# A change to a kernel

A Trainium2 kernel in raw Bass. Each change is traced through the code before it is run; then its result is given, and at the end why.

## The inputs

From the reference program:

~~~python
D_MODEL = 1024
BATCH = 1
SEQ = 256
DEPTH = 4
GRID_W = 64
CTX_LEN = 256
N_MIXERS = 3
EPS = 1e-6
NEG_INF = -1e30
ROPE_BASE = 10000.0
ADA_STD = 0.02
A_HEADS = 16
A_KV_HEADS = 4
A_HEAD_DIM = 64
A_WINDOW = 128
A_BLOCK = 128
A_WIDTH = A_HEADS * A_HEAD_DIM
A_KV_WIDTH = A_KV_HEADS * A_HEAD_DIM
A_IN = 2 * A_WIDTH + 2 * A_KV_WIDTH
B_HEADS = 8
B_NOPE = 128
B_ROPE = 64
B_VDIM = 128
B_Q_RANK = 256
B_KV_RANK = 128
B_BLOCK = 128
B_WIDTH = B_HEADS * B_VDIM
B_IN = B_Q_RANK + B_KV_RANK + B_ROPE + B_WIDTH
C_HEADS = 4
C_QK_DIM = 128
C_V_DIM = 256
C_QK_WIDTH = C_HEADS * C_QK_DIM
C_WIDTH = C_HEADS * C_V_DIM
C_CONV = 5
C_CHUNK = 128
C_IN = 2 * C_QK_WIDTH + 3 * C_WIDTH + 4 * C_HEADS
F_BIAS = 3.0
DEPTH_2 = 1
HEAD_DIM = 64
NSA_HEADS = 8
NSA_KV_GROUPS = 2
SWA_HEADS = 8
SWA_KV_GROUPS = 2
FOX_HEADS = 8
MIX_WIDTH = 8 * HEAD_DIM
N_BRANCH = 3
Q_BLOCK = 128
CMP_LEN = 32
CMP_STRIDE = 16
CMP_HIDDEN = 256
SLC_LEN = 64
SLC_TOPK = 8
NSA_WINDOW = 256
SWA_WINDOW = 128
def setup_inputs(seed=0):
    out = dict(first_inputs(seed))
    for name, value in second_inputs(seed + 1).items():
        if name != "x":
            out[name + "_2"] = value
    return out
def setup_inputs(seed=0):
    import zlib
    import numpy as np
    out = dict(_drawn_inputs(seed))
    spreads = {}
    factors = {'l0_sink': 8.0,
     'l1_g_qa': 3.462,
     'l3_sink': 8.0,
     'norm_mix_2': 3.319,
     'qk_gain_2': 5.247,
     'cmp_pos_2': 4.487,
     'sinks_2': 22.164,
     'conv_b_2': 6.197,
     'norm_ffn_2': 4.503}
    for name, (base, spread) in spreads.items():
        noise = np.random.default_rng([zlib.crc32(name.encode()), seed]).standard_normal(out[name].shape)
        drawn = base * np.exp(spread * noise) if base else spread * noise
        out[name] = jnp.asarray(drawn.astype(out[name].dtype))
    for name, factor in factors.items():
        out[name] = (out[name] * factor).astype(out[name].dtype)
    return out
~~~

## The kernel

This version passes the check below. Parts that the changes do not touch are left out, as marked.

~~~python
from contextlib import ExitStack
import numpy as np
import concourse.bass as bass
from concourse import mybir
F32 = mybir.dt.float32
ALU = mybir.AluOpType
ACT = mybir.ActivationFunctionType
AX_X = mybir.AxisListType.X
P = 128
D = 1024
DC = D // P
SEQ = 256
LT = SEQ // P
TILES = 2 * LT
HALF = 512
STRIP = 32
BLOCK = DC * HALF
# ... lines 18 to 20 left out
PAIRS = 3
QUAD_TURN, QUAD_OUT = 2, 3
SLOTS = 8
# ... lines 24 to 29 left out
C_HEADS, C_QK, C_V, C_TAPS = 4, 128, 256, 5
HEADS2, DIM2 = 8, 64
N_CMP, CMP_LEN, CMP_STRIDE, CMP_HID = 15, 32, 16, 256
FF = 2816
FFC = FF // P
FIRST_ORDER = [0, 2, 1, 4, 3, 6, 5, 7]
BUCKETS = 32
BRANCH_ORDER = (1, 2, 0)
BEFORE_BRANCHES = 5
SC_PARTS = 8
HEADS_TURNED = (12, 14, 18)
P_ORDER = [(0, 0), (1, 0), (0, 1), (1, 1)] + [(b, t) for b in range(2, 7) for t in range(2)]
EARLY = 4
START_BANKS = [0, 1, 2, 3, 0, 1, 0, 1] + [4, 5, 6, 7, 2, 3, 0, 1]
TURNED_EARLY = 6
LATE_MODULATION = {6: 8, 8: 9, 14: 10, 16: 11}
EPS = 1e-6
NEG = -1e30
# ... lines 48 to 59 stand in the diff
    for layer, kind in enumerate(KINDS):
        if kind == "window":
            names = ("q0", "ada 4", "q1", "ada 5", "kv", "z0") if layer == 0 else ("q0", "q1", "kv", "z0")
            blocks += [(f"{layer} {n}", BLOCK) for n in names]
            blocks += [(f"{layer + (what == 'ada')} {what}{'' if what == 'z' else ' '}{i}", BLOCK) for what, i in BESIDE_BLOCKS[layer]]
        elif kind == "latent":
            blocks += [(f"{layer} down", BLOCK), (f"{layer} z0", BLOCK), (f"{layer} z1", BLOCK),
                       (f"{layer} uq", 2 * B_HEADS * (B_NOPE + B_ROPE)),
                       (f"{layer} ukv", B_HEADS * (B_NOPE + B_V))]
        else:
            blocks += [(f"{layer} v0", BLOCK), (f"{layer} gates", DC * 16)]
            blocks += [(f"{layer} {n}", BLOCK) for n in ("qk0", "qk1", "v1", "o0", "o1", "z0", "z1")]
        if kind != "window":
            blocks += [(f"{layer + 1} ada {i}", BLOCK) for i in range(EARLY)]
        if layer + 1 < len(KINDS):
            blocks += [(f"{layer} out0", BLOCK), (f"{layer + 1} ada 4", BLOCK), (f"{layer} out1", BLOCK), (f"{layer + 1} ada 5", BLOCK)]
        else:
            blocks += [(f"{layer} out0", BLOCK), (f"{layer} out1", BLOCK)]
    blocks += [(f"s p{i}", BLOCK) for i in range(6)] + [("s small", DC * 32), ("s p6", BLOCK)]
    blocks += [("s m0", BLOCK), ("s cmp_k", BLOCK), ("s cmp_v", BLOCK), ("s m1", BLOCK), ("s cmp_w2", 4 * DIM2)]
    blocks += [(f"s m{i}", BLOCK) for i in range(2, 6)]
    blocks += [(f"s branch{i}", BLOCK) for i in BRANCH_ORDER] + [("s out0", BLOCK), ("s out1", BLOCK)]
# ... lines 82 to 85 left out
BLOCK_AT = {name: i for i, (name, _) in enumerate(BLOCKS)}
# ... lines 87 to 92 left out
def branch_items():
    merge = lambda j, a=0, b=DC: [("m", (j, k), 0.87) for k in range(a, b)]
    items = [("cum", 0, 1.1), ("hid", 0, 1.9), ("cumT", 0, 1.2), ("hid", 1, 1.9), ("hidT", 0, 0.3)] + merge(2)
    items += [("hidT", 1, 0.3), ("cmp begin", 0, 0.0)] + merge(3, 0, 4) + [("cmp", 0, 1.0)] + merge(3, 4)
    items += merge(4) + [("cmpT", 0, 0.2)]
    items += merge(5)
    for k in range(DC):
# ... lines 100 to 105 left out
BRANCH_AT, BRANCH_END, _spent = [[] for _ in range(BRANCH_STEPS)], {}, 0.0
_items = branch_items()
_total = sum(_c for _, _, _c in _items)
for _name, _k, _c in _items:
    _step = BRANCH_STEPS - 1 if (_name, _k) == ("br", 7) else int(BRANCH_STEPS * _spent / _total)
    BRANCH_AT[_step].append((_name, _k))
    if _name not in ("m", "sc") or _k[1] == (DC - 1 if _name == "m" else SC_PARTS - 1):
# ... lines 113 to 115 left out
def group_stages():
    va = lambda n: ("va" * n)[:n]
    out = []
    for layer, kind in enumerate(KINDS):
        last = layer == len(KINDS) - 1
        q_tiles = LT if last else TILES
        if layer == 0:
            out += [("0 ada", "v" * 2 * EARLY), ("0 hT", va(DC))]
# ... lines 124 to 126 left out
        if kind == "window":
            owners = "".join("v" if what in ("q rope", "k rope") else "a" for what, _ in WINDOW_QKV)
            if layer:
                out += [(f"{layer} qkv", owners[0])] + last_turn + [(f"{layer} qkv", owners[1]), last_gate, (f"{layer} qkv", owners[2:])]
            else:
                for at, o in enumerate(owners):
                    out += [(f"0 ada{LATE_MODULATION[at]}", "v")] if at in LATE_MODULATION else []
# ... lines 134 to 136 left out
            for what, i, _ in BESIDE[layer]:
                out += [(f"{layer} z{i}", "v")] if what == "z" else [(f"{layer + 1} ada{2 * i}", "v"), (f"{layer + 1} ada{2 * i + 1}", "v")]
# ... lines 139 to 147 left out
        if kind != "window":
            out += [(f"{layer + 1} ada{i}", "v") for i in range(2 * EARLY)]
        if kind == "latent":
            out += [(f"{layer} oT", va(DC))]
        if kind == "mlstm":
            out += [(f"{layer} oT", va(6)), (f"{layer} y0", "vv"), (f"{layer} oT", "va"), (f"{layer} y0", "vv")]
        else:
            out += [(f"{layer} y0", "v" * q_tiles)]
# ... lines 156 to 166 left out
            ("s zT", "va"), ("s p", "a"), ("s qkT", va(BEFORE_BRANCHES)), ("s m0", "a"), ("s qkT", va(10)[BEFORE_BRANCHES:]), ("s m", "a")]
    owners = {"cum": "v", "hid": "a", "cumT": "v", "hidT": "a", "cmp begin": "v", "cmpT": "v", "sc": "v", "pT": "va", "m": "a", "br": "v"}
    for name, k, _ in branch_items():
        if name == "cmp" or (name in ("m", "sc") and k[1]):
            continue
        stage = "s branch" if name == "br" else "s cmp" if name == "cmp begin" else f"s {name}"
        out += [(stage, owners[name][(k if name == "pT" else 0) % len(owners[name])])]
    out += [("s branch", "v" * 3), ("s yT", "va"), ("s branch", "v"), ("s out", "v"), ("s yT", "va"), ("s out", "vv"), ("s h2T", "va"),
            ("s out", "v"), ("s h2T", "va"), ("s ff", "v" * FFC)]
    return out
STAGES = {}
OWNERS = ""
GROUP_STAGE = []
for _stage, _owners in group_stages():
    STAGES.setdefault(_stage, []).extend(range(len(OWNERS), len(OWNERS) + len(_owners)))
    GROUP_STAGE += [_stage] * len(_owners)
    OWNERS += _owners
BESIDE_STAGES = [f"{_l + (_w == 'ada')} {_w}{_j}" for _l, _steps in BESIDE.items() for _w, _i, _ in _steps
# ... lines 185 to 191 stand in the diff
    if _stage == "2 quads":
        BANK_OF.append(_last)
        BEFORE.append(None)
        continue
    BANK_OF.append(START_BANKS[_g] if _g < len(START_BANKS) else (_last + 1) % (2 if _g in BESIDE_GROUPS else BANKS))
    BEFORE.append(_holder.get(BANK_OF[-1]))
    _holder[BANK_OF[-1]] = _g
V_UPTO = [0]
for _o in OWNERS:
    V_UPTO.append(V_UPTO[-1] + (_o == "v"))
QUAD_HEAD = (0, 2, 8, 10)
Z_CHUNKS = [h // 2 + 2 * e for h in QUAD_HEAD for e in range(2)]
SLOT_OF = [Z_CHUNKS.index(c) for c in range(DC)]
Q_ORDER = [4 * (2 * (c // 4) + half) + c % 4 for c in range(8) for half in range(2)]
PAIRED = [c + 4 * half for c in range(4) for half in range(2)]
VECTORS = {}
_at = 0
for _n, _k in ([(f"{i} {n}", k) for i in range(len(KINDS)) for n, k in (("g_pre", 8), ("g_post", 8), ("b_ada", 24))]
# ... lines 210 to 219 left out
def build(nc, dram, out):
    with ExitStack() as ctx:
        def sbuf(name, shape):
            return ctx.enter_context(nc.sbuf_tensor(name, shape, F32))
        sems = {}
        def flag(name):
            if name not in sems:
                sems[name] = ctx.enter_context(nc.semaphore(name.replace(" ", "_")))
            return sems[name]
        ring = sbuf("ring", [P, RING, BLOCK])
# ... lines 230 to 237 left out
        cond = sbuf("cond_sb", [P, DC, 2])
# ... lines 239 to 241 left out
        cond_strip = sbuf("cond_strip", [P, DC, STRIP])
# ... lines 243 to 253 left out
        X, XN, HT, QT, KT, V, Z, R = (region(i) for i in range(8))
# ... lines 255 to 258 left out
        hT, qT, kT = feats(HT), feats(QT), feats(KT)
# ... lines 260 to 280 left out
        oT = feats(R)
        neg_top, floor = logf, gsum
        gate_logits, small_logits = probs_t[0:16, 1, :], probs_t[:, 1, 0:SEQ]
        hT2 = HT[:, 0:2048].rearrange("p (c t) -> p c t", c=DC)
# ... lines 285 to 322 left out
        bank = [ctx.enter_context(nc.psum_tensor(f"bank{i}", [P, HALF], F32)) for i in range(8)]
        score_bank, turned_bank = [bank[4], bank[5]], [bank[3], bank[6]]
        o_bank = [bank[2], bank[7]]
        ff_banks = [bank[4], bank[5], bank[6], bank[7]]
# ... lines 327 to 330 left out
        made, saved_v, saved_a = flag("made"), flag("saved_by_vector"), flag("saved_by_scalar")
# ... lines 332 to 338 left out
        w_out, w_saved = flag("w_out"), flag("w_saved")
# ... lines 340 to 345 left out
        def wait_saved(eng, stage, upto_group=None):
            groups = groups_of(stage)
            by_v, by_a = saved_counts(groups[-1 if upto_group is None else upto_group - 1] + 1)
# ... lines 349 to 354 left out
        def rows(t):
            return slice(t * P, (t + 1) * P)
        attention = {}
        window, first_pair, n_pairs = {}, {}, 0
        for layer in (0, 3):
# ... lines 360 to 372 left out
        for t in range(TILES):
            lat = t < LT
            keys = slice(0, 2 * SEQ) if lat else slice(SEQ, 2 * SEQ)
            for h in range(B_HEADS):
                at, cols = slice(64 * (h % 2), 64 * (h % 2) + 64), slice(B_V * h, B_V * (h + 1))
                units.append(dict(
# ... lines 379 to 381 left out
                    values=[v[:, s, cols] for s in range(0 if lat else LT, TILES)],
# ... lines 383 to 385 left out
        for kind in ("sliding", "forget", "selected"):
            for t in (1, 0):
                n = P * (t + 1)
                for q in range(2):
                    for part in ("selected", "window") if kind == "selected" else (kind,):
                        i = ("selected", "window", "sliding", "forget").index(part)
                        values = []
# ... lines 393 to 405 left out
                        branch_quads.append(dict(
                            part=part, t=t, first=part != "window", last=part != "selected",
                            values=[[w for w in values if w[3] == half] for half in range(2)],
# ... lines 409 to 430 left out
        def part_bank(b, i):
            return bank[4 + (7 * b + i) % 4]
# ... lines 433 to 443 left out
        for layer, kind in enumerate(KINDS):
# ... lines 445 to 462 left out
        def modulation_group(layer, i):
            if layer or i >= 2 * EARLY:
                return STAGES[f"{layer} ada{i}"][0]
            return STAGES["0 ada"][FIRST_ORDER.index(i)]
        def z_group(layer, i):
            return STAGES[f"{layer} z{i}"][0] if KINDS[layer] == "window" else STAGES[f"{layer} z"][i]
        def y_groups(layer):
            return groups_of(f"{layer} y0") + groups_of(f"{layer} y1")
# ... lines 471 to 473 left out
        def beside(layer):
            products, turns, tanhs, z_saves, ada_saves, step = {}, {}, {}, {}, {}, 0
            for what, i, per_step in BESIDE[layer]:
                for at in range(0, DC, per_step):
# ... lines 478 to 486 left out
        for layer in range(len(KINDS)):
            z_before[layer], y_before[layer] = tanhs_before, total
            total += 2 * (LT if layer == 3 else TILES)
            tanhs_before += DC
# ... lines 491 to 511 left out
        def _(pe):
            mm = nc.tensor.matmul
            def begin(g):
                assert g == groups_begun[0], (g, groups_begun, GROUP_STAGE[g])
                groups_begun[0] += 1
                return free_bank(g)
            def free_bank(g):
# ... lines 519 to 524 left out
                return bank[BANK_OF[g]]
            def weights(name):
                i = BLOCK_AT[name]
                pe.wait_ge(weights_in[i % RING], 16 * (i // RING + 1))
                return ring[:, i % RING, :]
            def project(g, pairs, out=None, stop_inc=True):
                ps = begin(g)
                dst = ps[0:pairs[0][0].shape[1], 0:pairs[0][1].shape[1]]
                for k, (a, b) in enumerate(pairs):
                    last = mm(dst, a, b, start=(k == 0), stop=(k == len(pairs) - 1))
                return last.then_inc(made, 1)
            def weights_done():
                block_free_at.append(groups_begun[0])
            def turn_group(g, sources):
                ps = begin(g)
                at = 0
                for src in sources:
                    k, m = src.shape
                    last = nc.tensor.transpose(ps[0:m, at:at + k], src, ident[0:k, 0:k])
                    at += k
                last.then_inc(made, 1)
            def by_chunk(w, width, a, b):
                return lambda k: w[:, k * width + a:k * width + b]
            def token_major(groups, name, src, tiles, chunks=DC, width=HALF, a=0, b=HALF):
                w = by_chunk(weights(name), width, a, b)
                for g, t in zip(groups, tiles):
                    last = project(g, [(src[:, k, rows(t)], w(k)) for k in range(chunks)])
                return last
            def feature_major(groups, w, src, firsts, width=HALF, chunks=DC, n=2 * SEQ):
                for g, a in zip(groups, firsts):
                    last = project(g, [(w[:, k * width + a:k * width + a + P], src[:, k, 0:n]) for k in range(chunks)])
                return last
            def modulation_products(layer, i, chunks):
                g = modulation_group(layer, 2 * i)
                if chunks[0] == 0:
                    begin(g)
                w = ring[:, 0, :] if (layer, i) == (0, 0) else weights(f"{layer} ada {i}")
                for k in chunks:
                    if (layer, i) == (0, 0) and k % (DC // 2) == 0:
                        pe.wait_ge(flag("first_half_in") if k == 0 else weights_in[0], 16)
                    strip = slice(STRIP * (k % 4), STRIP * (k % 4 + 1))
                    last = mm(bank[BANK_OF[g]][strip, :], cond_strip[:, k, :], w[:, k * HALF:(k + 1) * HALF],
                              start=(k < 4), stop=(k >= 4), tile_position=(0, strip.start))
                if chunks[-1] == DC - 1:
                    last.then_inc(made, 1)
                    weights_done()
            def modulation_turn(layer, i):
                g = modulation_group(layer, 2 * i + 1)
                pe.wait_ge(saved_v, V_UPTO[modulation_group(layer, 2 * i) + 1])
                ps = begin(g)
                for j in range(4):
                    last = mm(ps[:, 2 * j:2 * j + 2], row_buffer(layer, i)[:, rows(j)], strip_sum[:, 0:2], start=True, stop=True)
                last.then_inc(made, 1)
            def beside_step(layer, i):
                products, turns = beside(layer)[0:2]
                if i in turns:
                    modulation_turn(layer + 1, turns[i])
                if i in products:
                    what, j, chunks = products[i]
                    if what == "z":
# ... lines 585 to 590 stand in the diff
                    begin(g)
                w = weights(f"{layer} z{Z_CHUNKS[i] // 4}")
                a = P * (Z_CHUNKS[i] % 4)
                for k in chunks:
                    last = mm(bank[BANK_OF[g]][:, 0:n], w[:, k * HALF + a:k * HALF + a + P], hT[:, k, 0:n],
                              start=(k == 0), stop=(k == DC - 1))
                if chunks[-1] == DC - 1:
                    last.then_inc(made, 1)
                    if i % 4 == 3:
                        weights_done()
            def merge_products(j, chunks):
                g = STAGES["s m"][j - 1] if j else STAGES["s m0"][0]
                if chunks[0] == 0:
                    begin(g)
                w = weights(f"s m{j // 2}")
                for k in chunks:
                    last = mm(bank[BANK_OF[g]][:, :], hT2[:, k, rows(j % 2)], w[:, k * HALF:(k + 1) * HALF],
                              start=(k == 0), stop=(k == DC - 1))
                if chunks[-1] == DC - 1:
                    last.then_inc(made, 1)
                    if j % 2:
                        weights_done()
            def strips(g, pairs, n):
                ps = begin(g)
                for k, (a, b) in enumerate(pairs):
                    strip = slice(STRIP * (k % 4), STRIP * (k % 4 + 1))
                    last = mm(ps[strip, 0:n], a, b, start=(k < 4), stop=(k >= len(pairs) - 4), tile_position=(0, strip.start))
                last.then_inc(made, 1)
            def cumulated():
                ps = begin(STAGES["s cum"][0])
                pe.wait_ge(flag("logf_ready"), 2)
                mm(ps[:, 0:8], upto, logf[:, 0, :], start=True, stop=True)
                mm(ps[:, 8:16], ones, logf[:, 0, :], start=True, stop=False)
                mm(ps[:, 8:16], upto, logf[:, 1, :], start=False, stop=True).then_inc(made, 1)
            def cumulated_turn():
                wait_saved(pe, "s cum")
                ps = begin(STAGES["s cumT"][0])
                for t in range(LT):
                    nc.tensor.transpose(ps[0:8, rows(t)], gsum[:, t, :], ident)
                    last = mm(ps[64:72, rows(t)], gsum[:, t, :], ident, start=True, stop=True)
                last.then_inc(made, 1)
            def hidden_products(w):
                pe.wait_ge(flag("windows_ready"), w + 1)
                block_ = weights(("s cmp_k", "s cmp_v")[w])
                strips(STAGES["s hid"][w], [(windows[:, w, c, :], block_[:, CMP_HID * c:CMP_HID * (c + 1)]) for c in range(16)], CMP_HID)
                weights_done()
            def hidden_turn(w):
                wait_saved(pe, "s hid", w + 1)
                ps = begin(STAGES["s hidT"][w])
                for k in range(2):
                    last = mm(ps[:, 30 * k:30 * k + 30], hid[:, w, rows(k)], strip_sum[:, 0:30], start=True, stop=True)
                last.then_inc(made, 1)
            def compressed():
                wait_saved(pe, "s hidT")
                ps = bank[BANK_OF[STAGES["s cmp"][0]]]
                w = weights("s cmp_w2")[:, 0:4 * DIM2].rearrange("p (w k d) -> p w k d", w=2, k=2)
                for k in range(2):
                    mm(ps[0:30, 0:DIM2], hidT[:, 0, k, :], w[:, 0, k, :], start=(k == 0), stop=(k == 1))
                for g in range(2):
                    for k in range(2):
                        last = mm(ps[0:N_CMP, DIM2 * (g + 1):DIM2 * (g + 2)], hidT[:, 1, k, N_CMP * g:N_CMP * (g + 1)],
                                  w[:, 1, k, :], start=(k == 0), stop=(k == 1))
                last.then_inc(made, 1)
                weights_done()
            def compressed_scores(part):
                if part == 0:
                    wait_saved(pe, "s cmpT")
                    wait_saved(pe, "s qkT")
                    begin(STAGES["s sc"][0])
                if part == SC_PARTS // 2:
                    pe.wait_ge(flag("half_compared"), 1)
                ps, g, h = bank[BANK_OF[STAGES["s sc"][0]]], part // 4, part % 4
                at = slice(64 * g, 64 * g + 64)
                for t in range(LT):
                    a = N_CMP * (8 * g + 4 * t + h)
                    last = mm(ps[:, a:a + N_CMP], qkT[at, h, rows(t)], kcT[at, :], start=True, stop=True)
                if part == SC_PARTS // 2 - 1:
                    last.then_inc(flag("half_compared"), 1)
                if part == SC_PARTS - 1:
                    last.then_inc(made, 1)
# ... lines 671 to 674 left out
            def branch_products(i):
                m, half, t = branch_of[i]
                pe.wait_ge(b_saved, 8 * (BRANCH_ORDER.index(m) + 1))
                w = weights(f"s branch{m}")
                project(STAGES["s branch"][i], [(o2T[:, 4 * m + k, rows(t)], w[:, D * k + HALF * half:D * k + HALF * (half + 1)])
# ... lines 680 to 682 left out
            def branch_step(i):
                for name, k in BRANCH_AT[i]:
# ... lines 685 to 694 left out
                    elif name == "cmp begin":
                        begin(STAGES["s cmp"][0])
# ... lines 697 to 707 left out
            def modulation_blocks(layer, which):
                for i in which:
                    modulation_products(layer, i, range(DC))
                    modulation_turn(layer, i)
            def gate_groups(layer):
                for i, g in enumerate(groups_of(f"{layer} gate")):
                    pe.wait_ge(flag("diagonals"), sum(2 if l == 3 else 4 for l in range(layer)) + i + 1)
                    project(g, [(ones, diag[:, i // 2, i % 2, :])])
# ... lines 716 to 721 left out
            def rope_groups(stage, raw_stage, sources):
                wait_saved(pe, raw_stage)
                for g, src in zip(groups_of(stage), sources):
                    project(g, [(turn, src)])
            def attend(key):
                units, u0 = attention[key], first_unit[key]
                n, groups_before = len(units), groups_begun[0]
                def scores(i):
# ... lines 730 to 732 left out
                    for k, (a, b) in enumerate(q["scores"]):
                        last = mm(score_bank[u % 2][:, 0:q["n"]], a, b, start=(k == 0), stop=(k == len(q["scores"]) - 1))
# ... lines 735 to 743 left out
                def outputs(i):
# ... lines 745 to 748 left out
                    w = q["values"][0].shape[1]
                    for s, val in enumerate(q["values"]):
                        last = mm(o_bank[u % 2][:, 0:w], probs_t[:, u % 2, rows(s)], val,
                                  start=(s == 0), stop=(s == len(q["values"]) - 1))
# ... lines 753 to 764 left out
            def attend_branches():
# ... lines 766 to 797 left out
                def outputs(k):
# ... lines 799 to 802 left out
                    for half, values in enumerate(w["values"]):
                        if w["first"] and w["out"] >= 1:
                            pe.wait_ge(b_saved, 2 * w["out"] - 1 + half)
                        if w["part"] == "selected":
                            for j, e, strip, _, _ in values:
                                mm(o_bank[half][64 * strip:64 * strip + 64, 0:P], vc[:, e, :],
                                   pcT[:, w["t"], branch_pairs[2 * k + j]["heads"][e], :], start=True, stop=False)
                        for s in range(w["t"] + 1):
                            for j, e, strip, _, k0 in values:
                                a = P * ((w["t"] + 1) * e + s)
                                last = mm(o_bank[half][64 * strip:64 * strip + 64, 0:P], vv[:, s, k0:k0 + 64],
# ... lines 814 to 828 left out
            def attend_window(layer):
                pairs, p0 = window[layer], first_pair[layer]
                n, k0, groups_before = len(pairs), p0 // 2, groups_begun[0]
                def scores(i):
# ... lines 833 to 835 left out
                    for e in range(2):
                        at = slice(64 * e, 64 * e + 64)
                        mm(score_bank[e][:, 0:q["n"]], qT[at, q["c"], rows(q["t"])], kT[at, q["kv"] // 2, q["keys"]],
# ... lines 839 to 848 left out
                def outputs(k):
# ... lines 850 to 852 left out
                    if k0 + k >= 2:
                        pe.wait_ge(w_saved, k0 + k - 1)
                    dst = o_bank[(k0 + k) % 2]
                    for e in range(2):
                        value = slice(A_DIM * (q["kv"] + e), A_DIM * (q["kv"] + e + 1))
                        for s, tile in enumerate(q["tiles"]):
                            for j in range(2):
                                last = mm(dst[64 * j:64 * j + 64, rows(e)], v[:, tile, value],
                                          turned_of[:, 2 * ((p + j) % PAIRS) + e, rows(s)],
                                          start=(s == 0), stop=(s == len(q["tiles"]) - 1))
# ... lines 863 to 874 left out
                pe.wait_ge(w_saved, k0 + n // 2 - 1)
            def leave_banks(groups):
                by_v, by_a = saved_counts(groups)
                pe.wait_ge(saved_v, by_v)
                pe.wait_ge(saved_a, by_a)
            def mlstm():
                n, groups_before = len(decay), groups_begun[0]
                def scores(i):
# ... lines 883 to 888 left out
                    mm(score_bank[i % 2][:, 0:q["width"]], qT[:, q["h"], rows(q["t"])],
                       qT[:, 4 + q["h"], q["first"]:2 * SEQ], start=True, stop=True).then_inc(d_scores, 1)
# ... lines 891 to 895 left out
                    for j in range(len(q["tiles"])):
                        last = nc.tensor.transpose(turned_bank[i % 2][:, rows(j)], decay_rows[i % 3][q["base"]][:, rows(j)], ident)
                    last.then_inc(d_turned, 1)
                def outputs(i):
# ... lines 900 to 903 left out
                    for j, s in enumerate(q["tiles"]):
                        last = mm(o_bank[i % 2][:, 0:C_V], decay_turned[:, i % 2, rows(j)], v[:, s, C_V * q["h"]:C_V * (q["h"] + 1)],
                                  start=(j == 0), stop=(j == len(q["tiles"]) - 1))
# ... lines 907 to 919 left out
            def turn_heads(t):
                pe.wait_ge(flag("heads_normed"), C_HEADS * (t + 1))
                for half in range(2):
                    turn_group(STAGES["2 oT"][2 * t + half], [o[:, t, rows(4 * half + j)] for j in range(4)])
            def seven_products(layer, b):
                w = weights(f"{layer} {QUADS[b]}").rearrange("p (k n) -> p k n", k=DC)
# ... lines 926 to 928 left out
                begin(STAGES[f"{layer} quads"][b])
                def product(i, tokens, columns):
                    for j in range(2):
                        for k in range(4):
                            left, right = (columns, tokens) if by_feature else (tokens, columns)
                            last = mm(part_bank(b, i)[:, SEQ * j:SEQ * j + SEQ], left[:, k, rows(j)], right[:, k, :], start=k == 0, stop=k == 3)
# ... lines 935 to 950 left out
                product(4, s3, part_of(w, 1, 0)).then_inc(parts_made, 1)
                pe.wait_ge(parts_v, 6 * b + 1)
                product(5, s4, part_of(w, 1, 1)).then_inc(parts_made, 1)
                pe.wait_ge(parts_v, 6 * b + 2)
                pe.wait_ge(sums_made, 4 * b + 4)
                product(6, part_of(hT, 1, 1), t4).then_inc(made, 1)
            def output_projection(layer, tiles):
                groups, src = y_groups(layer), oT if KINDS[layer] == "mlstm" else qT
                chunk = lambda k: SLOT_OF[k] if KINDS[layer] == "window" else k
                for half in range(2):
                    w = weights(f"{layer} out{half}")
                    for t in range(tiles):
                        if KINDS[layer] == "mlstm" and half == 0:
                            if t == 2:
                                pe.wait_ge(d_tsaved, len(decay))
                                pe.wait_ge(d_saved, len(decay))
                                turn_heads(3)
# ... lines 968 to 975 stand in the diff
                            modulation_turn(layer + 1, 4)
                    weights_done()
                    if layer < 3:
                        modulation_products(layer + 1, 4 + half, range(DC))
            def turn_outputs(layer, tiles):
                for c, g in enumerate(groups_of(f"{layer} oT")):
                    turn_group(g, [o[:, t, rows(c)] for t in range(tiles)])
                wait_saved(pe, f"{layer} oT")
            def z_groups(layer, tiles):
                groups = list(groups_of(f"{layer} z"))
                for half in range(2):
                    token_major(groups[half * tiles:], f"{layer} z{half}", hT, range(tiles))
                    weights_done()
            def first_turn(c, tiles):
                ps = bank[BANK_OF[STAGES["0 hT"][c]]]
                for t in tiles:
                    last = nc.tensor.transpose(ps[:, rows(t)], xn[:, t, rows(c)], ident)
                return last
            pe.wait_ge(flag("cond_ready"), 1)
            for i in FIRST_ORDER:
# ... lines 996 to 1000 left out
                if i % 2 == 0:
                    modulation_products(0, i // 2, range(DC))
# ... lines 1003 to 1007 left out
            for layer, kind in enumerate(KINDS):
                tiles = LT if layer == 3 else TILES
                before = 4 * layer
                if layer == 0:
                    for c, g in enumerate(groups_of("0 hT")):
                        begin(g)
                        first_turn(c, range(TILES - 1 if c < TURNED_EARLY else 0, TILES)).then_inc(made, 1)
                if kind == "window":
                    if layer:
                        wait_tile(f"{layer} hT", tiles - 1)
                    for at, (g, (what, c)) in enumerate(zip(groups_of(f"{layer} qkv"), WINDOW_QKV)):
# ... lines 1019 to 1023 left out
                        elif not layer and at in LATE_MODULATION:
# ... lines 1025 to 1027 left out
                            else:
                                modulation_products(0, i // 2, range(DC))
                        if (layer, at) == (0, 0):
                            ps, w = begin(g), weights("0 q0")
                            for k in range(DC):
                                wait_saved(pe, "0 hT", k + 1)
                                last = mm(ps[:, :], w[:, k * HALF:k * HALF + P], hT[:, k, :], start=(k == 0), stop=(k == DC - 1))
                            last.then_inc(made, 1)
                        elif what in ("q rope", "k rope"):
                            pe.wait_ge(saved_a, saved_counts(group_of_qkv(layer, what[0], c) + 1)[1])
                            project(g, [(turn, (qT if what == "q rope" else kT)[:, c, 0:SEQ])])
                        elif what == "v":
                            token_major([g], f"{layer} kv", hT, [c], a=256)
                        else:
                            w = weights(f"{layer} q{c // 4}" if what == "q" else f"{layer} kv")
# ... lines 1043 to 1046 left out
                    z_products(layer, tiles, 0, range(DC))
                    wait_saved(pe, f"{layer} gate")
                    attend_window(layer)
                elif kind == "latent":
# ... lines 1051 to 1057 left out
                    feature_major(groups_of(f"{layer} kpe"), weights(f"{layer} down"), hT, (384,))
# ... lines 1059 to 1066 left out
                    w, width = weights(f"{layer} uq"), B_HEADS * (B_NOPE + B_ROPE)
                    for g, (what, c) in zip(groups_of(f"{layer} q"), LATENT_Q):
                        if what == "turned":
                            pe.wait_ge(saved_a, saved_counts(g - 2)[1])
                            project(g, [(turn, q_rope[:, c, 0:SEQ])])
# ... lines 1072 to 1074 left out
                    w = weights(f"{layer} ukv")
                    feature_major(groups_of(f"{layer} k"), w, rankT[:, 2:3, :], range(0, 1024, P), 2048, 1)
                    groups = list(groups_of(f"{layer} v"))
                    for half in range(2):
                        last = token_major(groups[4 * half:], f"{layer} ukv", rankT[:, 2:3, :], range(TILES), chunks=1,
# ... lines 1080 to 1083 left out
                else:
# ... lines 1085 to 1093 left out
                    w, g = weights(f"{layer} gates"), STAGES[f"{layer} gate logits"][0]
                    project(g, [(w[:, 16 * k:16 * k + 16], hT[:, k, :]) for k in range(DC)])
# ... lines 1096 to 1103 left out
                    ps = begin(STAGES[f"{layer} cum"][0])
                    pe.wait_ge(flag("logf_ready"), 1)
                    for i, a in enumerate((ones, upto, since)):
                        last = mm(ps[:, 32 * i:32 * i + 32], a, logf[:, :, :].rearrange("p t k -> p (t k)"), start=True, stop=True)
                    last.then_inc(made, 1)
                    groups = list(groups_of(f"{layer} z"))
                    for half in range(2):
                        token_major(groups[tiles * half:tiles * half + 1], f"{layer} z{half}", hT, range(1))
# ... lines 1112 to 1114 left out
                        token_major(groups[tiles * half + 1:tiles * half + tiles], f"{layer} z{half}", hT, range(1, tiles))
# ... lines 1116 to 1122 left out
            project(STAGES["s rev"][0], [(table[:, :], rev_hot)])
            groups = groups_of("s p")
            for at, (i, t) in enumerate(P_ORDER):
                if i == 0:
                    wait_tile("s hT", t)
                token_major([groups[at]], f"s p{i}", hT2, [t])
# ... lines 1129 to 1132 left out
                if (i, t) == (6, 0):
                    wait_saved(pe, "s p", 12)
                    pe.wait_ge(saved_v, V_UPTO[STAGES["s small logits"][0] + 1])
                    ps = begin(STAGES["s small"][0])
                    for r in range(LT):
                        last = mm(ps[:, 32 * r:32 * r + 32], small_logits[:, rows(r)], strip_sum[:, :], start=True, stop=True)
                    last.then_inc(made, 1)
                    for g, c0 in zip(groups_of("s zT"), (1024, 384)):
                        turn_group(g, [vv[:, r, c0:c0 + P] for r in range(LT)])
                if (i, t) == (5, 1):
                    w = weights("s small")
# ... lines 1144 to 1161 left out
            groups = groups_of("s out")
# ... lines 1163 to 1181 left out
            groups = groups_of("s ff")
# ... lines 1183 to 1188 left out
            for f, g in enumerate(groups):
                gated_products(f, begin(g), rows(1) if f < 2 else slice(0, SEQ)).then_inc(made, 1)
# ... lines 1191 to 1193 left out
            for f in range(late):
                w = weights(f"s down{f // 4}")
                pe.wait_ge(saved_v, V_UPTO[groups[f] + 1])
# ... lines 1197 to 1203 left out
            for t in range(LT):
                for half in range(2):
                    for f in range(late, FFC):
                        pe.wait_ge(saved_v, V_UPTO[groups[f] + 1])
# ... lines 1208 to 1211 left out
        def _(dve):
# ... lines 1213 to 1220 left out
            def wait_made(g):
                dve.wait_ge(made, g + 1)
# ... lines 1223 to 1258 left out
            def gate_diagonals(layer):
                dve.wait_ge(saved_v, V_UPTO[modulation_group(layer, 11) + 1])
                dve.wait_ge(made, groups_of(f"{layer} hT")[-1] + 1)
# ... lines 1262 to 1310 left out
            def attend_window(layer):
                pairs, p0 = window[layer], first_pair[layer]
                n, k0 = len(pairs), p0 // 2
                def row_maximum(i):
# ... lines 1315 to 1317 left out
                    slot, s = 2 * (p % PAIRS), 2 * p % SLOTS
# ... lines 1319 to 1330 left out
                def save_output(k):
                    q = pairs[2 * k]
                    dve.wait_ge(w_out, k0 + k + 1)
                    vec_op.tensor_tensor(
                        qT[:, 2 * q["q"]:2 * q["q"] + 2, rows(q["t"])],
                        o_bank[(k0 + k) % 2][:, 0:2 * P].rearrange("p (c t) -> p c t", c=2),
                        zT[:, q["h"] // 2:q["h"] // 2 + 3:2, rows(q["t"])], ALU.mult).then_inc(w_saved, 1)
# ... lines 1338 to 1345 left out
            def attend(key):
# ... lines 1347 to 1361 left out
                def save_output(i):
# ... lines 1363 to 1367 left out
                    src = o_bank[u % 2][:, 0:q["out"].shape[1]]
# ... lines 1369 to 1377 left out
            def save_windows(w):
                wait_saved(dve, "s zT", w + 1)
                for a in range(2):
                    src = shifted[:, w, :, 16 * a:16 * a + 240].rearrange("p g (n c r) -> p c g n r", n=N_CMP, c=8)[:, :, :, :, 0]
# ... lines 1382 to 1492 left out
            def attend_branches():
                n = len(branch_pairs)
                def row_maximum(i):
                    q, slot, s = branch_pairs[i], 2 * (i % PAIRS), 2 * i % SLOTS
# ... lines 1497 to 1530 left out
            def mlstm(layer):
# ... lines 1532 to 1573 left out
                for b in range(len(QUADS)):
# ... lines 1575 to 1600 left out
                    dve.wait_ge(made, STAGES[f"{layer} quads"][b] + 1)
# ... lines 1602 to 1711 left out
            def save_heads(t):
                ps = wait_made(STAGES["2 oT"][2 * t])
# ... lines 1714 to 1720 left out
            def residual(layer, tiles):
                groups = y_groups(layer)
                def gated(i):
                    half, t = i // tiles, i % tiles
                    ps = wait_made(groups[i])
# ... lines 1726 to 1734 left out
                for t in range(tiles):
# ... lines 1736 to 1739 left out
                    dve.wait_ge(saved_v, V_UPTO[groups[tiles + t] + 1])
# ... lines 1741 to 1757 left out
            for layer, kind in enumerate(KINDS):
# ... lines 1759 to 1794 left out
                elif kind == "latent":
# ... lines 1796 to 1807 left out
                    for g, (what, c) in zip(groups_of(f"{layer} q"), LATENT_Q):
                        if what == "turned":
                            rope([g], [q_rope[:, c, 0:SEQ]])
                        elif owner(g, "v"):
                            ps = wait_made(g)
                            vec_op.tensor_copy(qT[:, c, :], ps[:, :]).then_inc(saved_v, 1)
# ... lines 1814 to 1904 left out
        def _(sc):
            act_op = nc.scalar.activation
            def wait_made(g):
                sc.wait_ge(made, g + 1)
# ... lines 1909 to 1941 left out
            def gate_feature_tanh(layer, tiles, i):
                ps, n = wait_made(z_group(layer, i)), P * tiles
                act_op(zT[:, Z_CHUNKS[i], 0:n], ps[:, 0:n], ACT.Tanh, scale=0.5).then_inc(flag("z_tanh"), 1)
# ... lines 1945 to 1948 left out
            def attend_window(layer):
                pairs, p0 = window[layer], first_pair[layer]
                n = len(pairs)
                def exponentials(i):
                    p, q = p0 + i, pairs[i]
                    slot, s, w = 2 * (p % PAIRS), 2 * p % SLOTS, q["n"] + 1
# ... lines 1955 to 1994 left out
            def attend_branches():
                n = len(branch_pairs)
                def exponentials(i):
                    q, slot, s = branch_pairs[i], 2 * (i % PAIRS), 2 * i % SLOTS
# ... lines 1999 to 2065 left out
            def mlstm(layer):
                def chunk_tanh(c):
# ... lines 2068 to 2070 left out
                    act_op(qk_tanh[:, c % 2, :], qT[:, c, :], ACT.Tanh, scale=0.5).then_inc(flag("qk_tanh"), 1)
# ... lines 2072 to 2141 left out
            def save_heads(t):
                ps = wait_made(STAGES["2 oT"][2 * t + 1])
# ... lines 2144 to 2241 left out
        def _(pool):
# ... lines 2243 to 2272 left out
            for layer, kind in enumerate(KINDS):
                if layer == 3:
                    pool.wait_ge(made, STAGES["3 hT"][-1] + 1)
# ... lines 2276 to 2285 left out
                if kind == "mlstm":
                    for b, name in enumerate(QUADS):
# ... lines 2288 to 2293 left out
                        if b == 3:
                            pool.wait_ge(made, STAGES[f"{layer} gate"][-1] + 1)
# ... lines 2296 to 2299 left out
                        if b:
                            pool.wait_ge(made, STAGES[f"{layer} quads"][b - 1] + 1)
# ... lines 2302 to 2349 left out
        def _(sp):
            sp.dma_start(cond[:, :, :], dram["cond"]).then_inc(flag("cond_in"), 16)
            for i, (_, used) in enumerate(BLOCKS):
                if i >= RING:
                    if i - RING < len(block_free_at):
                        sp.wait_ge(made, block_free_at[i - RING])
# ... lines 2356 to 2386 left out
    for layer, kind in enumerate(KINDS):
# ... lines 2388 to 2446 left out
    for layer in range(len(KINDS)):
# ... lines 2448 to 2523 left out
~~~

## The check

Each version is built for the chip and then run in the instruction-level simulator with its race detector on. The run must end, and the outputs must be finite and agree with the reference within bounds. A version can fail by a data race, a semaphore race, a deadlock, NaN or inf, wrong values, a read of memory that it has not written, or a refusal by the build. The simulator fills memory that was never written with NaN and refuses most reads of bytes that still belong to an earlier tile.

## Change 1, to the kernel above

~~~diff
--- before.py
+++ after.py
@@ -48,12 +48,14 @@
 LOWEST = -3.0e38
 KINDS = ("window", "latent", "mlstm", "window")
 NEXT = (1, 2, 3, "s")
-BESIDE = {0: [("z", 1, 4), ("z", 2, 2), ("z", 3, 4), ("ada", 0, 8), ("ada", 1, 8), ("z", 4, 4), ("z", 5, 4),
+BESIDE = {0: [("z", 1, 4), ("z", 2, 2), ("z", 3, 4), ("ada", 0, 8), ("z", 4, 2), ("z", 5, 4), ("ada", 1, 8),
               ("z", 6, 4), ("z", 7, 4), ("ada", 2, 8), ("ada", 3, 8)],
           1: [("ada", 0, 8), ("ada", 1, 8), ("ada", 2, 8), ("ada", 3, 8)],
           2: [("ada", 0, 8), ("ada", 1, 8), ("ada", 2, 8), ("ada", 3, 8)],
           3: [("z", i, 4) for i in range(1, 8)]}
-BESIDE_BLOCKS = {0: [("ada", 0), ("ada", 1), ("z", 1), ("ada", 2), ("ada", 3)], 3: [("z", 1)]}
+BESIDE_BLOCKS = {0: [("ada", 0), ("z", 1), ("ada", 1), ("ada", 2), ("ada", 3)], 3: [("z", 1)]}
+FIRST_OUTPUTS = {0: {30: (0, 0, 3), 31: (0, 3, 6), 32: (0, 6, 8), 33: (1, 0, 4), 34: (1, 4, 8)},
+                 3: {14: (0, 0, 3), 15: (0, 3, 6), 16: (1, 0, 3), 17: (1, 3, 6), 18: (0, 6, 8)}}
 def weight_blocks():
     blocks = []
     blocks += [(f"0 ada {i}", BLOCK) for i in range(EARLY)]
@@ -185,7 +187,7 @@
                  for _j in ((_i,) if _w == "z" else (2 * _i, 2 * _i + 1))] + ["s m"]
 BESIDE_STAGES += [f"s {_n}" for _n in ("cum", "hid", "cumT", "hidT", "cmp", "cmpT", "sc", "pT")]
 BESIDE_GROUPS = [_g for _n in BESIDE_STAGES for _g in STAGES[_n]] + STAGES["s branch"][:8]
-BESIDE_GROUPS += STAGES["2 oT"][:6] + STAGES["2 y0"][:2]
+BESIDE_GROUPS += STAGES["2 oT"][:6] + STAGES["0 y0"][:2] + STAGES["2 y0"][:2] + STAGES["3 y0"][:2]
 BANK_OF, BEFORE, _holder = [], [], {}
 for _g, _stage in enumerate(GROUP_STAGE):
     _last = BANK_OF[-1] if BANK_OF else -1
@@ -585,6 +587,20 @@
                         z_products(layer, LT if layer == 3 else TILES, j, chunks)
                     else:
                         modulation_products(layer + 1, j, chunks)
+                if layer in FIRST_OUTPUTS and i in FIRST_OUTPUTS[layer]:
+                    first_outputs(layer, *FIRST_OUTPUTS[layer][i])
+            def first_outputs(layer, t, a, b):
+                g, tiles = y_groups(layer)[t], LT if layer == 3 else TILES
+                if a == 0:
+                    begin(g)
+                w = weights(f"{layer} out0")
+                for slot in range(a, b):
+                    pe.wait_ge(w_saved, first_pair[layer] // 2 + slot // 2 * tiles + t + 1)
+                    k = Z_CHUNKS[slot]
+                    last = mm(bank[BANK_OF[g]][:, :], qT[:, slot, rows(t)], w[:, k * HALF:(k + 1) * HALF],
+                              start=(slot == 0), stop=(slot == DC - 1))
+                if b == DC:
+                    last.then_inc(made, 1)
             def z_products(layer, tiles, i, chunks):
                 g, n = z_group(layer, i), P * tiles
                 if chunks[0] == 0:
@@ -968,8 +984,13 @@
                             wait_tile(f"{layer} oT", t)
                         if KINDS[layer] == "window" and half == 0 and t == tiles - 1:
                             pe.wait_ge(w_saved, (first_pair[layer] + len(window[layer])) // 2)
-                        project(groups[half * tiles + t],
-                                [(src[:, chunk(k), rows(t)], w[:, k * HALF:(k + 1) * HALF]) for k in range(DC)])
+                        if KINDS[layer] == "window" and half == 0 and t < 2:
+                            done = max(b for g, _, b in FIRST_OUTPUTS[layer].values() if g == t)
+                            if done < DC:
+                                first_outputs(layer, t, done, DC)
+                        else:
+                            project(groups[half * tiles + t],
+                                    [(src[:, chunk(k), rows(t)], w[:, k * HALF:(k + 1) * HALF]) for k in range(DC)])
                         if half and t:
                             turn_tile(f"{NEXT[layer]} hT", t - 1, 4 * (layer + 1))
                         elif half and layer < 3:
~~~

### Trace

1. The hunks, in order.
 - `BESIDE[0]` becomes z1, z2, z3, ada0, z4 (2 chunks a step), z5, ada1, z6, z7, ada2, ada3. This sets PE issue order, group numbers and banks.
 - `BESIDE_BLOCKS[0]` becomes ada0, z1, ada1, ada2, ada3. This sets load order and ring slots.
 - `FIRST_OUTPUTS` is a new table of steps 30 to 34 (layer 0) and 14 to 18 (layer 3), each giving (tile, first slot, end slot).
 - `BESIDE_GROUPS` gains the first two y0 groups of layers 0 and 3, which moves them to banks 0 and 1.
 - `beside_step` calls a new `first_outputs`, which touches qT, the `out0` ring slot, a bank, `w_saved` and `made`.
 - `output_projection` skips or finishes tiles 0 and 1 of half 0 in the window layers.

2. Step numbers in layer 0. z1 takes steps 0-1, z2 2-5, z3 6-7, ada0 8, z4 11-14, z5 15-16, ada1 17, z6 20-21, z7 22-23, ada2 24, ada3 27. The exact numbering rests on the left-out loop of `beside`, but the sequence is the table's. The output steps begin at 30, after all of these. In layer 3 seven z chunks at two steps each fill 0 to 13, and the outputs begin at 14. The new groups therefore begin after the beside groups. `group_stages` builds its z and ada groups from the same `BESIDE`, so the `begin` assertion sees the same permutation. Lines 139 to 147 are left out.

3. Do the y0 groups use banks that attention holds? Attention uses `score_bank` 4, 5, `turned_bank` 3, 6 and `o_bank` 2, 7. A group in `BESIDE_GROUPS` gets `(_last + 1) % 2`, bank 0 or 1. `begin(g)` goes through `free_bank(g)`, whose body is left out, with `BEFORE[g]` recomputed from the new banks. Each y0 tile is a 512-column fp32 output, exactly one 2 KiB bank. In layer 3 tile 0 is left open while tile 1 begins, but they are consecutive groups in different banks, so their `start` flags clear different zero regions.

4. Accumulation across calls. Tile 0 of layer 0 runs slots 0-2, 3-5, 6-7, with `start` at slot 0, `stop` at slot 7 and one increment of `made`. Layer 3 tile 0 runs 0-2, 3-5, then 6-7 at step 18. Layer 3 tile 1 runs 0-2 and 3-5, then `done` is 6 and `output_projection` runs 6-7. In layer 0 both `done` values are 8, so nothing is repeated. `made` rises for tile 0 before tile 1 in both layers, in group order.

5. Are the qT slots ready? The wait is `first_pair // 2 + slot // 2 * tiles + t + 1`. In layer 0, tile 0: slot 0 waits for 1, slot 2 for 5, slot 7 for 13; tile 1 slot 7 waits for 14 of 16. In layer 3 relative to its base: tile 0 slot 7 waits for 7, tile 1 slot 7 for 8 of 8. `save_output` increments `w_saved` once per quad after writing `qT[:, 2q:2q+2, rows(t)]`. The formula takes the quads as q outer, t inner; lines 360 to 372 that fix this are left out. Value 14 belongs to quad 13, not the last one, so the PE has room to have issued its products by step 34. No cycle shows.

6. Weights for the new products: `k = Z_CHUNKS[slot]` inverts `SLOT_OF[k]`, so each slot meets its own chunk. `weights(f"{layer} out0")` waits for the load, and `weights_done` for out0 is still called by `output_projection` after half 0. That use is covered.

7. Ring release. `weights_done` does `block_free_at.append(groups_begun[0])`, and SP, for block i, does `sp.wait_ge(made, block_free_at[i - RING])`. The nth append therefore frees the nth block of the list. Question: does release order still match load order in layer 0, or does each entry at least cover the readers of its block?

8. Old order. `z_products` appends only when `i % 4 == 3`. z3 releases z0, then ada0, ada1, and z7 releases z1, then ada2, ada3. The old list ada0, ada1, z1, ada2, ada3 matches.

9. New order. `Z_CHUNKS` is [0, 2, 1, 3, 4, 6, 5, 7], so z4 to z7 all read block z1 (chunk // 4 = 1). Appends come as z3, ada0, ada1 (step 17), z7 (step 23), ada2, ada3. The list is z0, ada0, z1, ada1, ada2, ada3. Calling z1's index a, `block_free_at[a]` is appended by ada1 and `[a+1]` by z7. The entries for z1 and ada1 are swapped. ada1's slot is freed late, which is harmless.

10. Does the count appended by ada1 nevertheless cover z6 and z7? `m1` and `cmp_w2` in the passing code also finish out of list order: `cmp` releases before merge 3 ends. There merge 3's group has already begun, so `groups_begun` includes it and the made count waits for it. Here, at step 17, with ada1's product group numbered G, the append is G+1. z6 calls `begin` at step 20 and z7 at step 22, both with larger numbers. `made >= G+1` is met as ada1's last product completes, before z6's matmuls read anything.

11. Consequence on SP. Block a+RING goes into the same slot `i % RING`. Its wait is only `made >= G+1`, and SP's earlier wait, for ada0, is lower. The DMA writes the ring slot while the PE reads `w[:, k * HALF + a:...]` from it for z6 and z7. On the PE side, `weights("0 z1")` waits `weights_in >= 16 * (i // RING + 1)`, which the old load already met; it does not hold off the new one. RING is left out, but for any value the wrong release index is a, and the later blocks of the list provide a block a+RING. With RING 4, for instance, it would be `0 out0`. Lines after the SP wait are left out; the printed wait is the one that guards the slot.

12. Does timing hide it? z6 and z7 are spread over four attention steps with score and output waits between, while the Trainium skill's DMA page puts a transfer's fixed cost near 2 µs. The overwrite can land among those reads, giving z6 and z7 wrong weights. The detector needs only the missing order.

13. Weighing: bank choice, accumulation and `w_saved` counts hold on the printed lines. The swapped release leaves a ring load unordered with the z6 and z7 matmul reads on every schedule. Wrong gate values could follow, but the unordered access would be reported first. The forecast is a data race in the ring slot of `0 z1`.

Verdict before the run: it fails with a data race (chance of passing: 10 in 100).

### Result

The version failed with a data race.

~~~text
RaceCondition: Single-core race (core 0)
READ(ring) without proper synchronization with prior op WRITE(ring) that updates weights_in_2 to 80, but this READ only waited on weights_in_2 >= 64. The prior op is SDMA packets on HWDGE queue of SP (qSPDynamicHW) engines 0,1,2,3,4,5,6,7,8,9,10,11,12,13,14,15 (#22 on engine 0).
Prior Instruction I-10707 :  SP DMACopy wait:S[made]>=57 out=[dt.float32@ring_set+8192:[[12288, 128], [1, 4096]]] in=[dt.float32@stream_set+7340032:[[4096, 128], [1, 4096]]] queue=qSPDynamicHW mode=Copy oob_is_err=True cce_op=AluOpType.bypass single_packet=False ant_dge_precooked=True  update:S[weights_in_2]+=16
Current Instruction I-845 :  PE Matmult wait:S[weights_in_2]>=64 out=[dt.float32@bank0_set:[[512, 128], [1, 512]]] in=[dt.float32@arena_set+8192:[[32768, 128], [1, 512]], dt.float32@ring_set+8320:[[12288, 128], [1, 128]]] start_tensor_calc=True stop_tensor_calc=False tile_size=(128, 128) tile_position=(0, 0) 
~~~

## Trying a fix

Steps 9 to 11 found it. The write is the load of `1 ada 3`, block 14, waiting only `made>=57`; the read at `ring_set+8320` is z6's in `0 z1`, block 11. `RING` is 3. The load list must follow the release order: ada1 before z1.

~~~diff
--- before.py
+++ after.py
@@ -54,5 +54,5 @@
           2: [("ada", 0, 8), ("ada", 1, 8), ("ada", 2, 8), ("ada", 3, 8)],
           3: [("z", i, 4) for i in range(1, 8)]}
-BESIDE_BLOCKS = {0: [("ada", 0), ("z", 1), ("ada", 1), ("ada", 2), ("ada", 3)], 3: [("z", 1)]}
+BESIDE_BLOCKS = {0: [("ada", 0), ("ada", 1), ("z", 1), ("ada", 2), ("ada", 3)], 3: [("z", 1)]}
 FIRST_OUTPUTS = {0: {30: (0, 0, 3), 31: (0, 3, 6), 32: (0, 6, 8), 33: (1, 0, 4), 34: (1, 4, 8)},
                  3: {14: (0, 0, 3), 15: (0, 3, 6), 16: (1, 0, 3), 17: (1, 3, 6), 18: (0, 6, 8)}}
~~~

Blocks 9 to 14 become z0, ada0, ada1, z1, ada2, ada3, the order of the appends, so `0 out0` waits for z7's count before it takes the slot of `0 z1`. z4 then needs block 12, which waits only for z0, released by z3 at step 7: no cycle. The early outputs are untouched. The main risk is in them: the left-out quad order and attention loop must match their `w_saved` waits and steps up to 34. Chance of passing: 85 in 100.

The patched version passed the check.

The pass confirms that loading `ada1` before `z1` removes the reported race; the patched version was not run on a chip. It cures the fault: z7's append now guards the slot of `0 z1`. That the load list must follow the release order was too strict: an entry has only to cover the last reader of its own block, as those of `m1` and `cmp_w2` in step 10 do out of order. `BESIDE`, the bank move and the early outputs stay. Given up is the earlier load of `z1`, which now waits for z0's release instead of that of `kv`. The forecast's quad order and attention loop were guesses at left-out lines; the pass bears them out in the simulator.

## Why change 1 failed

The code decides it: `weights_done()` appends in PE order and SP waits on `block_free_at[i - RING]`, so release n must cover the last reader of block n. Before the change these lines were protected because `BESIDE` released the blocks in the order in which `BESIDE_BLOCKS` loaded them. A chip would be exposed too: nothing holds the DMA back from those reads, and the Trainium skill's page "Trainium Architecture — The Big Picture" calls unsynchronised concurrent access to the same memory a real hazard.

The trace in hindsight. Steps 9 to 11 decided it and hold: the swapped entries, the append of G+1 before z6 and z7 begin, and the SP wait that admits the next load. The message puts G+1 at 57; the `0 out0` of step 11 was an example for RING 4. Steps 2, 3, 5 and 11 leaned on left-out lines: the step numbering, `free_bank`, the quad order and RING. The patched version's pass settles in the simulator the bank move, the `w_saved` counts and the early output products, which it keeps. The overwrite timing in step 12 was not observed. The trace named no second fault, and the patched version showed none.

To carry over. When a change reorders weight blocks or the steps that read them in a ring whose release list is filled in program order, write both orders side by side and check that each release covers the last reader of the block at its own index.
